# Transformer layer: gated feed-forwards, stick-breaking attention, and gated recurrent mixing

A Trainium2 kernel in Tile, and a series of changes to it. Each change is traced through the code, then its result is given.

The layer loads tiles of up to 128 rows, transposes them on TensorE, normalises them and runs the first feed-forward as seven block products. Each fp32 operand of these products is split into an F32R high and low part, and `products` accumulates three matmul passes per contraction block in PSUM. `early_products` computes products 1 and 2 for the first four weight blocks and parks product 1 and the SiLU of their sum in `pd`, while the remaining tiles arrive and `prep_rest` and `start_weights` build further operands. `first_products` and `Second` then finish the feed-forward, the projections, attention and recurrence follow, and a second feed-forward ends the layer. Pool slots per tag and tracked tile dependencies order the data, and `issue_after` only places instructions on one engine's queue.

## The inputs

The reference program's inputs, by name, type and shape:

~~~text
x_prompt: float32 [1, 1024, 1024]
x_sample: float32 [1, 32, 1024]
cache_sb_k: float32 [1, 1, 1024, 8, 64]
cache_sb_v: float32 [1, 1, 1024, 8, 64]
state_hgrn: float32 [1, 1, 4, 128, 128]
ffn1_norm: float32 [1, 1024]
ffn1_w_in: float32 [1, 1024, 5632]
ffn1_w_out: float32 [1, 2816, 1024]
mix_norm: float32 [1, 1024]
w_in: float32 [1, 1024, 3584]
sb_q_gain: float32 [1, 64]
sb_k_gain: float32 [1, 64]
hg_lb_logits: float32 [2, 512]
sb_out_gain: float32 [1, 64]
hg_out_gain: float32 [1, 128]
w_out: float32 [1, 1024, 1024]
ffn2_norm: float32 [1, 1024]
ffn2_w_in: float32 [1, 1024, 5632]
ffn2_w_out: float32 [1, 2816, 1024]
~~~

## The kernel

This version passes the check below. Parts that the changes do not touch are left out, as marked.

~~~python
from contextlib import ExitStack
import concourse.bass as bass
import concourse.tile as tile
from concourse import mybir
from concourse._compat import with_exitstack
from concourse.masks import make_identity
F32 = mybir.dt.float32
F32R = mybir.dt.float32r
U8 = mybir.dt.uint8
AF = mybir.ActivationFunctionType
ALU = mybir.AluOpType
PSUM = bass.MemoryType.PSUM
DRAM = bass.MemoryType.DRAM
P = 128
D = 1024
KC = D // P
TP = 1024
TS = 32
T = TP + TS
GROUPS = ((0, 384), (384, 768), (768, T))
NG = len(GROUPS)
TG = 384
FF = 2816
FC = FF // P
PAST = 1024
EPS = 1e-6
NEG = -1e30
ENGINES = {mybir.EngineType.PE, mybir.EngineType.Activation, mybir.EngineType.DVE, mybir.EngineType.Pool}
PASSES = ((0, 0), (0, 1), (1, 0))
class Ctx:
    pass
def col(g, pool, name, ap, n):
    t = pool.tile([P, n], F32, name=name)
    g.nc.sync.dma_start(t, ap)
    return t
def first_consts(g, pool, w):
    nc = g.nc
    g.ident = pool.tile([P, P], F32, name="ident")
    make_identity(nc, g.ident)
    g.ones = pool.tile([P, P], F32, name="ones")
    nc.vector.memset(g.ones, 1.0)
    g.eps = pool.tile([P, 1], F32, name="eps")
    nc.vector.memset(g.eps, EPS)
    g.g1 = col(g, pool, "g1", w["ffn1_norm"].rearrange("o (c p) -> p (o c)", p=P), KC)
    g.r = pool.tile([P, T], F32, name="rstd")
    g.mh = pool.tile([P, 1], F32, name="mh")
    nc.vector.memset(g.mh, -0.5)
def more_consts(g, pool, tmp, w):
    nc = g.nc
    g.identr = pool.tile([P, P], F32R, name="identr")
    nc.vector.tensor_copy(g.identr, g.ident)
    g.bd = pool.tile([P, P], F32, name="bd")
# ... lines 53 to 55 left out
    m = tmp.tile([P, P], F32, name="mtmp")
# ... lines 57 to 59 left out
    g.cmask = pool.tile([P, P], F32R, name="cmask")
    nc.vector.tensor_copy(g.cmask, m)
    g.smask = pool.tile([P, TS], F32, name="smask")
# ... lines 63 to 65 left out
    for lv in (1, 2, 4, 8, 16, 32, 64):
        nb = P // (2 * lv)
        f = tmp.tile([P, 64], F32, name="lmtmp", bufs=2)
# ... lines 69 to 75 left out
        u = pool.tile([P, 64], U8, name=f"lmask{lv}")
# ... lines 77 to 80 left out
    def col64(name, ap):
        t = pool.tile([P, 1], F32, name=name)
        for h in range(2):
            nc.sync.dma_start(t[64 * h:64 * h + 64, :], ap.rearrange("o p -> p o"))
        return t
    qg = col64("qg", w["sb_q_gain"])
    g.qg = pool.tile([P, 1], F32, name="qgs")
# ... lines 88 to 93 left out
    mx = pool.tile([P, 4], F32, name="mx")
    nc.vector.tensor_tensor(out=mx, in0=lg[:, 0, :], in1=lg[:, 1, :], op=ALU.max)
    ex = pool.tile([P, 2, 4], F32, name="ex")
# ... lines 97 to 99 left out
    sm = pool.tile([P, 4], F32, name="sm")
    nc.vector.tensor_tensor(out=sm, in0=ex[:, 0, :], in1=ex[:, 1, :], op=ALU.add)
    nc.vector.reciprocal(sm, sm)
    g.lb = pool.tile([P, 4], F32, name="lb")
    nc.vector.tensor_tensor(out=g.lb, in0=ex[:, 0, :], in1=sm, op=ALU.mult)
    g.olb = pool.tile([P, 4], F32, name="olb")
    nc.vector.tensor_scalar(out=g.olb, in0=g.lb, scalar1=-1.0, scalar2=1.0, op0=ALU.mult, op1=ALU.add)
def behind(g, *ins):
    stack = ExitStack()
    for i in ins:
        if i is not None:
            stack.enter_context(g.tc.issue_after(i.ins))
    return stack
def gs(n):
    return slice(*GROUPS[n])
def gw(n):
    return GROUPS[n][1] - GROUPS[n][0]
def split(nc, hi, lo, src):
    nc.scalar.activation(hi, src, AF.Copy)
    return nc.vector.tensor_tensor(out=lo, in0=src, in1=hi, op=ALU.subtract)
class Slabs:
    def __init__(self, g, pool, todo):
        self.g, self.pool, self.todo, self.tiles, self.used, self.later = g, pool, todo, [], 0, []
    def load(self, srcs, on_pool, now=True):
        nc, pool = self.g.nc, self.pool
        raw = pool.tile([P, KC, P], F32, name="wraw", tag="wraw", bufs=2)
# ... lines 126 to 132 left out
        def parts():
            if on_pool:
                nc.gpsimd.tensor_scalar(out=h, in0=r, scalar1=1.0, scalar2=0.0, op0=ALU.mult, op1=ALU.add)
                nc.gpsimd.tensor_tensor(out=l, in0=r, in1=h, op=ALU.subtract)
            else:
                split(nc, h, l, r)
# ... lines 139 to 143 left out
    def ahead(self, n, now=True):
        while len(self.tiles) < min(n, len(self.todo)):
            self.load(*self.todo[len(self.tiles)], now=now)
    def split_next(self):
        self.later.pop(0)()
    def get(self, ahead=1):
        self.ahead(self.used + 1 + ahead)
        self.used += 1
        return self.tiles[self.used - 1]
def exp_ln_tables(g):
    with g.tc.high_priority():
        g.tc.keep_in_program_order(g.nc.scalar.preload_act_table_set("natural_log_exp_and_others"))
def rstd_of(g, r, ms, inv_n):
    nc = g.nc
    nc.scalar.activation(r, ms, AF.Ln, bias=g.eps[:, 0:1], scale=inv_n)
    nc.scalar.activation(r, r, AF.Exp, scale=-0.5)
    return r
CW = (256, 272)
BW = 528
NB = 2
HK = KC // 2
FH = FC // 2
HD = D // 2
def cols(c):
    return slice(0, CW[0]) if c == 0 else slice(CW[0], BW)
def prompt_of(b, c):
    return slice(512 * b + 256 * c, 512 * b + 256 * c + 256)
def block_pieces(a, e):
    edges = sorted({a, e} | {t for t in (512, TP, TP + 16) if a < t < e})
    for p, q in zip(edges, edges[1:]):
        if p >= TP:
            s = p - TP
            yield p, q, (s // 16) * BW + 512 + s % 16
        else:
            yield p, q, (p // 512) * BW + p % 512
PRODUCTS = {1: ("A11", "B11"), 6: ("S2", "T2"), 5: ("S1", "T1"), 7: ("S3", "T3"), 2: ("A12", "B21"),
            3: ("S4", "B22"), 4: ("A22", "T4")}
OPERANDS = ("B11", "B21", "T2", "T1", "T3", "B22", "T4")
def tile_w(pool, shape, nm, tag, bufs):
    return (pool.tile(shape, F32R, name=f"{nm}h", tag=f"{tag}h", bufs=bufs),
            pool.tile(shape, F32R, name=f"{nm}l", tag=f"{tag}l", bufs=bufs))
FIRST_OPERANDS = ("B11", "B21")
EARLY = 4
def operand_tiles(pool, c, names):
    return {o: tile_w(pool, [P, HK, CW[c]], f"{o}{c}", f"{o}{c}", 1) for o in names}
def operand_views(slot, *wanted):
    xs, at = [{}, {}], 0
    for c, names in wanted:
        n = HK * CW[c]
        for o in names:
            xs[c][o] = tuple(slot[:, at + i * n:at + (i + 1) * n].rearrange("p (k w) -> p k w", k=HK) for i in range(2))
            at += 2 * n
    return xs
def scaled(eng, out, x, gain, rr, k):
    eng.scalar_tensor_tensor(out=out, in0=x, scalar=gain[:, k:k + 1], in1=rr, op0=ALU.mult, op1=ALU.mult)
def prep_first(g, xc, rr, gain, xs, dst):
    for h, o in enumerate(FIRST_OPERANDS):
        for k in range(h * HK, h * HK + HK):
            scaled(g.nc.vector, dst[:, k, 0], xc[:, k, 0], gain, rr[:, 0], k)
        split(g.nc, *xs[o], dst[:, h * HK:h * HK + HK, 0, :])
def prep_rest(g, xc, rr, gain, xs, dst):
    nc = g.nc
    for k in range(KC):
        scaled(nc.vector, dst[:, k, 1], xc[:, k, 1], gain, rr[:, 1], k)
    b11, b12 = dst[:, 0:HK, 0, :], dst[:, 0:HK, 1, :]
    b21, b22 = dst[:, HK:KC, 0, :], dst[:, HK:KC, 1, :]
    sub = lambda eng, out, p, q: eng.tensor_tensor(out=out, in0=p, in1=q, op=ALU.subtract)
    sub(nc.vector, b11, b12, b11)
    split(nc, *xs["T1"], b11)
    sub(nc.gpsimd, b12, b22, b12)
    split(nc, *xs["B22"], b22)
    sub(nc.vector, b22, b22, b11)
    split(nc, *xs["T2"], b22)
    split(nc, *xs["T3"], b12)
    sub(nc.vector, b21, b21, b22)
    split(nc, *xs["T4"], b21)
def early_products(g, psp, xs, wts, pd, between=None):
    nc = g.nc
    for j0 in range(0, EARLY, 2):
        for c in range(2):
            w, cc = CW[c], cols(c)
            for j in (j0, j0 + 1):
                tmp = [g.wp.tile([P, CW[1]], F32, name=f"e{i}", tag="xp", bufs=3)[:, 0:w] for i in range(2)]
                for i, p in enumerate((1, 2)):
                    wn, xn = PRODUCTS[p]
                    ps = psp.tile([P, 512], F32, name="bk", tag="bk", bufs=8)[:, 0:w]
                    products(g, ps, wts.get(j, wn), xs[c][xn])
                    if i == 0:
                        nc.scalar.activation(tmp[0], ps, AF.Copy)
                    else:
                        nc.vector.tensor_tensor(out=tmp[1], in0=ps, in1=tmp[0], op=ALU.add)
                        nc.scalar.activation(tmp[1], tmp[1], AF.Silu)
                    nc.scalar.dma_start(pd[:, j, i, cc], tmp[i])
                if c == 0 and j + 1 < EARLY:
                    wts.load_a(j + 1)
                    wts.split_a(j + 1)
            if between is not None:
                between(j0, c)
def products(g, ps, wt, xt):
    for kk in range(HK):
        for n, (x, y) in enumerate(PASSES):
            mm = g.nc.tensor.matmul(ps, wt[x][:, kk, :], xt[y][:, kk, :], start=(kk == 0 and n == 0),
                                    stop=(kk == HK - 1 and n == len(PASSES) - 1))
    return mm
class InWeights:
    def __init__(self, g, pool, w_in):
        self.g, self.pool = g, pool
        self.v = w_in[0].rearrange("(k p) f -> p k f", p=P)
        self.raw, self.a, self.parts = {}, {}, {}
    def load_a(self, j):
        raw = self.g.wp.tile([P, KC, P], F32, name="wraw", tag="wraw", bufs=2)
        self.g.nc.sync.dma_start(raw, self.v[:, :, j * P:(j + 1) * P])
        self.raw[j] = [raw, None]
    def load_b(self, j):
        raw = self.pool.tile([P, KC, P], F32, name="braw", tag="braw", bufs=1)
        self.g.nc.sync.dma_start(raw, self.v[:, :, FF + j * P:FF + (j + 1) * P])
        self.raw[j][1] = raw
    def split_a(self, j):
        t = tile_w(self.g.wp, [P, KC, P], "w", "w", 2)
        split(self.g.nc, *t, self.raw[j][0])
        self.a[j] = t
    def sums(self, j):
        nc, pool = self.g.nc, self.pool
        a, b = self.raw[j]
        a11, a12, a21, a22 = a[:, 0:HK], a[:, HK:KC], b[:, 0:HK], b[:, HK:KC]
        s = {n: pool.tile([P, HK, P], F32, name=f"r{n}", tag="sr", bufs=4) for n in ("S1", "S2", "S3", "S4")}
        tt = nc.gpsimd.tensor_tensor
        tt(out=s["S1"], in0=a21, in1=a22, op=ALU.add)
        tt(out=s["S2"], in0=s["S1"], in1=a11, op=ALU.subtract)
        tt(out=s["S3"], in0=a11, in1=a21, op=ALU.subtract)
        tt(out=s["S4"], in0=a12, in1=s["S2"], op=ALU.subtract)
        s["A22"] = a22
        self.parts[j] = s
    def split(self, j, n):
        t = tile_w(self.pool, [P, HK, P], n, n, 1)
        split(self.g.nc, *t, self.parts[j][n])
        self.parts[j][n] = t
    def get(self, j, n):
        if n in ("A11", "A12"):
            k0 = 0 if n == "A11" else HK
            return [t[:, k0:k0 + HK] for t in self.a[j]]
        return self.parts[j][n]
def out_sums(g, pool, w_out, sd, q, h):
    nc = g.nc
    v = w_out[0].rearrange("(f j p) (e d) -> p j f e d", f=2, p=P, e=2)
    raw = pool.tile([P, 2, 2, 256], F32, name="oraw", tag="oraw", bufs=1)
    for f in range(2):
        nc.sync.dma_start(raw[:, f], v[:, q, f, :, 256 * h:256 * h + 256])
    s = pool.tile([P, 4, 256], F32, name="osum", tag="osum", bufs=1)
    a11, a21, a12, a22 = raw[:, 0, 0], raw[:, 0, 1], raw[:, 1, 0], raw[:, 1, 1]
    tt = nc.gpsimd.tensor_tensor
    tt(out=s[:, 0], in0=a21, in1=a22, op=ALU.add)
    tt(out=s[:, 1], in0=s[:, 0], in1=a11, op=ALU.subtract)
    tt(out=s[:, 2], in0=a11, in1=a21, op=ALU.subtract)
    tt(out=s[:, 3], in0=a12, in1=s[:, 1], op=ALU.subtract)
    nc.sync.dma_start(sd[:, q, :, 256 * h:256 * h + 256], s)
def first_products(g, psp, pool, post, xs, wts, w_out, gd, sd, pd, between=None):
    nc = g.nc
    stored = None
    for j in range(FC):
        gt = post.tile([P, NB, BW], F32, name="gt", tag="gt", bufs=2)
        for c in range(2):
            w, cc = CW[c], cols(c)
            s = {}
            tmp = lambda nm: post.tile([P, CW[1]], F32, name=nm, tag=nm, bufs=1)[:, 0:w]
            add = lambda out, other: nc.vector.tensor_tensor(out=out, in0=ps, in1=other, op=ALU.add)
            order = (1, 2, 6, 5, 7, 3, 4)
            if j < EARLY:
                order = order[2:]
                s["p1"] = tmp("p1")
                nc.sync.dma_start(s["p1"], pd[:, j, 0, cc])
                nc.sync.dma_start(gt[:, 0, cc], pd[:, j, 1, cc])
            for i, p in enumerate(order):
                wn, xn = PRODUCTS[p]
                ps = psp.tile([P, 512], F32, name="bk", tag="bk", bufs=8)[:, 0:w]
                mm = products(g, ps, wts.get(j, wn), xs[c][xn])
                if p == 1:
                    s["p1"] = tmp("p1")
                    nc.scalar.activation(s["p1"], ps, AF.Copy)
                elif p == 2:
                    add(gt[:, 0, cc], s["p1"])
                    nc.scalar.activation(gt[:, 0, cc], gt[:, 0, cc], AF.Silu)
                elif p == 6:
                    s["u2"] = tmp("u2")
                    add(s["u2"], s["p1"])
                elif p == 5:
                    s["u4"] = tmp("u4")
                    add(s["u4"], s["u2"])
                elif p == 7:
                    s["b2"], s["u3"] = tmp("b2"), tmp("u3")
                    add(s["b2"], s["u4"])
                    add(s["u3"], s["u2"])
                elif p == 3:
                    add(gt[:, 1, cc], s["u4"])
                    silu = nc.scalar.activation(gt[:, 1, cc], gt[:, 1, cc], AF.Silu)
                    nc.gpsimd.tensor_tensor(out=gt[:, 1, cc], in0=gt[:, 1, cc], in1=s["b2"], op=ALU.mult)
                else:
                    s["b1"] = tmp("b1")
                    added = add(s["b1"], s["u3"])
                    last = nc.gpsimd.tensor_tensor(out=gt[:, 0, cc], in0=gt[:, 0, cc], in1=s["b1"], op=ALU.mult)
                if j + 1 < FC:
                    if c == 0:
# ... lines 346 to 348 left out
                        elif i == 3:
                            if j + 1 >= EARLY:
                                wts.split_a(j + 1)
                            with behind(g, g.power if j == 0 else None):
                                wts.sums(j + 1)
                    elif wn not in ("A11", "A12"):
                        wts.split(j + 1, wn)
                if c == 1 and p == 5:
                    with behind(g, last, stored):
                        out_sums(g, pool, w_out, sd, j // 2, j % 2)
        stored = nc.sync.dma_start(gd[:, j], gt)
        if j == 1 and between is not None:
            with behind(g, mm, last, stored, added, silu):
                between()
class Second:
    ORDER = (1, 5, 3, 6, 7, 2, 4)
    WEIGHTS = {1: "A11", 2: "A12", 5: "S1", 3: "S4", 6: "S2", 7: "S3", 4: "A22"}
    def __init__(self, g, psp, qpool, ring, pool, w_out, gd, sd, xf, first):
# ... lines 367 to 377 left out
        for n, h, b, pl in (("B11", 0, 0, qpool), ("B12", 0, 1, qpool), ("B22", 1, 1, qpool), ("B21", 1, 0, pool)):
            self.q[n] = pl.tile([P, FH, BW], F32, name=f"q{n}", tag=f"q{n}", bufs=1)
        self.x = pool.tile([P, KC, NB, BW], F32, name="x", tag="x", bufs=1)
        quarter = lambda n, h, b, k, e: (self.q[n][:, k:e], gd[:, FH * h + k:FH * h + e, self.bm[b], :])
        half = lambda d, e: (self.x[:, d:e], xf[:, d:e])
        self.bulk = [[] for _ in self.todo]
        self.moved = nc.sync.dma_start(*quarter("B11", 0, 0, 0, 1))
# ... lines 385 to 394 left out
    def load_w(self, n):
        while len(self.loaded) < n and self.todo:
            p, k0 = self.todo.pop(0)
            e = min(k0 + 2, FH)
            raw = self.g.wp.tile([P, 2, HD], F32, name="oraw2", tag="wraw", bufs=2)
            with self.g.tc.issue_after(self.moved.ins):
                self.moved = self.g.nc.sync.dma_start(raw[:, 0:e - k0], self.src[self.WEIGHTS[p]][:, k0:e])
            for out, src in self.bulk.pop(0):
                with self.g.tc.issue_after(self.moved.ins):
                    self.g.nc.sync.dma_start(out, src)
            self.loaded.append((p, k0, e - k0, raw))
# ... lines 406 to 415 left out
    def operand(self, p):
        return {1: "B11", 2: "B21", 5: "B11", 3: "B22", 6: "B22", 7: "B12", 4: "B21"}[p]
    def sum_t(self, p, k):
        out, a, b = {5: ("B11", "B12", "B11"), 7: ("B12", "B22", "B12"), 6: ("B22", "B22", "B11"),
                     4: ("B21", "B21", "B22")}[p]
        q = self.q
        self.g.nc.gpsimd.tensor_tensor(out=q[out][:, k], in0=q[a][:, k], in1=q[b][:, k], op=ALU.subtract)
    def split_t(self, p, k):
        t = tile_w(self.ring, [P, BW], "t", "t", 2)
        split(self.g.nc, *t, self.q[self.operand(p)][:, k])
        self.t[p, k] = t
    def run(self, on=None):
        g, nc, pool = self.g, self.g.nc, self.pool
        steps = [(p, k) for p in self.ORDER for k in range(FH)]
        sums = {1: 5, 5: 7, 3: 6, 2: 4}
        x = self.x
        s1 = pool.tile([P, HK, BW], F32, name="s1", tag="s1", bufs=1)
        s5 = pool.tile([P, HK, BW], F32, name="s5", tag="s5", bufs=1)
        u2 = pool.tile([P, HK, BW], F32, name="u2", tag="u2", bufs=1)
        banks = None
        def ahead(i):
            if i < len(steps):
                p, k = steps[i]
                if k % 2 == 0:
                    self.split_w()
                self.split_t(p, k)
        ahead(0)
        for i, (p, k) in enumerate(steps):
            ahead(i + 1)
            if k == 0:
                banks = [self.psp.tile([P, 512], F32, name="bk", tag="bk", bufs=8) for _ in range(8)]
            wt, xt = self.wts.pop((p, k)), self.t.pop((p, k))
            for d in range(HK):
                for c in range(2):
                    for n, (a, b) in enumerate(PASSES):
                        nc.tensor.matmul(banks[2 * d + c][:, 0:CW[c]], wt[a][:, d * P:(d + 1) * P], xt[b][:, cols(c)],
                                         start=(k == 0 and n == 0),
                                         stop=(k == FH - 1 and n == len(PASSES) - 1))
                    if k == FH - 1:
                        self.done(p, d, c, banks[2 * d + c][:, 0:CW[c]], s1, s5, u2)
            if p in sums:
                self.sum_t(sums[p], k)
            if on is not None:
                if p in (2, 4):
                    on("k")
                if k == FH - 1:
                    on(f"p{p}")
    def done(self, p, d, c, ps, s1, s5, u2):
        nc = self.g.nc
        b1, b2 = self.bm
        x, cc = self.x, cols(c)
        add = lambda eng, out, a, b: eng.tensor_tensor(out=out, in0=a, in1=b, op=ALU.add)
        lo1, lo2, hi1, hi2 = x[:, d, b1, cc], x[:, d, b2, cc], x[:, HK + d, b1, cc], x[:, HK + d, b2, cc]
        if p == 1:
            nc.scalar.activation(s1[:, d, cc], ps, AF.Copy)
        elif p == 2:
            add(nc.vector, lo1, ps, lo1)
        elif p == 5:
            nc.scalar.activation(s5[:, d, cc], ps, AF.Copy)
            add(nc.gpsimd, lo1, lo1, s1[:, d, cc])
        elif p == 3:
            add(nc.vector, lo2, ps, lo2)
        elif p == 6:
            add(nc.vector, u2[:, d, cc], ps, s1[:, d, cc])
            add(nc.gpsimd, s5[:, d, cc], s5[:, d, cc], u2[:, d, cc])
            add(nc.gpsimd, lo2, lo2, s5[:, d, cc])
            add(nc.gpsimd, hi2, hi2, s5[:, d, cc])
            add(nc.gpsimd, hi1, hi1, u2[:, d, cc])
        elif p == 7:
            add(nc.vector, hi2, ps, hi2)
            add(nc.vector, hi1, ps, hi1)
        else:
            add(nc.vector, hi1, ps, hi1)
def x_rows(w, tt):
    if tt < TP // P:
        return w["x_prompt"][0, tt * P:(tt + 1) * P, :], P
    return w["x_sample"][0], TS
def load_tile(g, w, pool, psp, tt, xcs, rs, spare):
    nc = g.nc
    src, R = x_rows(w, tt)
    xt = pool.tile([P, D], F32, name="xt", tag="xt", bufs=3)
    g.landed = nc.sync.dma_start(xt[0:R], src)
    ss = pool.tile([P, 1], F32, name="ss", tag="ss", bufs=3)
    nc.scalar.activation(spare[0:R], xt[0:R], AF.Square, accum_out=ss[0:R])
    r = pool.tile([P, 1], F32, name="r", tag="r", bufs=3)
    nc.gpsimd.tensor_scalar(out=r[0:R], in0=ss[0:R], scalar1=1.0 / D, scalar2=EPS, op0=ALU.mult, op1=ALU.add)
    g.power = nc.gpsimd.tensor_tensor(out=r[0:R], in0=r[0:R], in1=g.mh[0:R], op=ALU.pow)
    dg = pool.tile([P, P], F32, name="dg", tag="dg", bufs=2)
    nc.vector.tensor_scalar(out=dg[0:R, 0:R], in0=g.ident[0:R, 0:R], scalar1=r[0:R, 0:1], scalar2=None, op0=ALU.mult)
    pr = psp.tile([P, 512], F32, name="bk", tag="bk", bufs=8)
    nc.tensor.matmul(pr[:, 0:R], g.ones[0:R, :], dg[0:R, 0:R], start=True, stop=True)
    if tt < 8:
        b, c, o = tt // 4, (tt % 4) // 2, (tt % 2) * P
        nc.vector.tensor_copy(rs[c][:, b, o:o + P], pr[:, 0:P])
    else:
        nc.vector.tensor_copy(rs[1][:, :, 256:272], pr[:, 0:TS].rearrange("p (b s) -> p b s", b=2))
    for h in range(2):
        pn = psp.tile([P, 4, P], F32, name="bk", tag="bk", bufs=8)
        for k in range(4):
            nc.tensor.transpose(pn[:, k, 0:R], xt[0:R, (4 * h + k) * P:(4 * h + k + 1) * P], g.ident[0:R, 0:R])
        if tt < 8:
            out, src = xcs[c][:, 4 * h:4 * h + 4, b, o:o + P], pn
        else:
            out = xcs[1][:, 4 * h:4 * h + 4, :, 256:272]
            src = pn[:, :, 0:TS].rearrange("p k (b s) -> p k b s", b=2)
        if h == 0:
            nc.scalar.activation(out, src, AF.Copy)
        else:
            nc.vector.tensor_copy(out, src)
class Stream:
    def __init__(self, gen, total, *places):
        self.gen, self.total, self.places, self.done, self.at = gen, total, places, 0.0, places[0]
    def advance(self, cost):
        self.done += cost
        n = len(self.places) - 1
        f = self.done / self.total * n
        i = min(int(f), n - 1)
        self.at = self.places[i] + (f - i) * (self.places[i + 1] - self.places[i])
def merge(*streams):
    live = list(streams)
    while live:
        for s in sorted(live, key=lambda s: s.at):
            try:
                cost = next(s.gen)
            except StopIteration:
                live.remove(s)
                break
            if cost is not None:
                s.advance(cost)
                break
        else:
            raise RuntimeError("all streams wait")
def project_stream(g, psp, xs, jobs):
    nc = g.nc
    later = []
    def run():
        nonlocal later
        later = [r for r in [f() for f in later] if r is not None]
    for gate, evacuate in jobs:
        while not gate():
            yield None
        wt = g.slabs.get()
        for n in range(NG):
            ps = psp.tile([P, 512], F32, name="pp", tag="pp", bufs=2)
# ... lines 560 to 567 left out
            if g.late:
                g.late.pop(0)(psp.tile([P, 512], F32, name="nms", tag="px", bufs=3))
# ... lines 570 to 573 left out
def sb_jobs(g, m, pool, psp, gi, outs):
# ... lines 575 to 578 left out
    def natural(src, n, out_p):
        nb = (min(GROUPS[n][1], TP) - GROUPS[n][0]) // P
        b0 = GROUPS[n][0] // P
        pt = psp.tile([P, 3, P], F32, name="pn", tag="px", bufs=3)
        for b in range(nb):
            nc.tensor.transpose(pt[:, b, :], src(b * P, P), g.ident)
        o = pool.tile([P, 3, P], F32, name="ko", tag="ko", bufs=1)
# ... lines 586 to 589 left out
    def natural_sample(src, out_s):
        pt = psp.tile([P, 3, P], F32, name="pns", tag="px", bufs=3)
        nc.tensor.transpose(pt[0:TS, 0, :], src, g.ident)
        os = g.wp.tile([P, TG], F32, name="kos", tag="xp", bufs=3)[0:TS, 0:P]
        nc.scalar.activation(os, pt[0:TS, 0, :], AF.Copy)
        nc.sync.dma_start(out_s[0, 0, :, hs, :].rearrange("p h d -> p (h d)"), os)
        return os
    def qk(nm, gain):
        def evacuate(n, ps):
            w = gw(n)
            if n == 0:
                setattr(t, nm, pool.tile([P, T], F32, name=nm, tag=nm, bufs=1))
            dst = getattr(t, nm)
            sq = g.wp.tile([P, TG], F32, name="sq", tag="xp", bufs=3)
# ... lines 604 to 606 left out
            def normed():
                with g.tc.high_priority():
                    ms = psp.tile([P, 512], F32, name="pms", tag="px", bufs=3)
# ... lines 610 to 621 left out
    def k_rows(n, dst):
        c0 = GROUPS[n][0]
        natural(lambda c, e: dst[:, c0 + c:c0 + c + e], n, outs["k_p"])
        if n == NG - 1:
            natural_sample(dst[:, TP:T], outs["k_s"])
    def v(n, ps):
        if n == 0:
            t.vT = pool.tile([P, TP], F32, name="vT", tag="vT", bufs=1)
# ... lines 630 to 634 left out
        vs = g.wp.tile([P, TG], F32, name="vs", tag="xp", bufs=3)
# ... lines 636 to 638 left out
        def sample_rows():
            os = natural_sample(vs[:, 0:TS], outs["v_s"])
            nc.sync.dma_start(m.vs[:, gi, :], os)
            t.sample_ready = True
        return [sample_rows]
    def rows(n):
        if n == 0:
            t.V = pool.tile([P, 8, 2, P], F32R, name="V", tag="V", bufs=1)
# ... lines 647 to 653 left out
def dup_q(g, dst, src, h):
    nc = g.nc
    own, oth = (slice(0, 64), slice(64, 128)) if h == 0 else (slice(64, 128), slice(0, 64))
    nc.scalar.activation(dst[own], src[own], AF.Copy)
    nc.vector.tensor_tensor(out=dst[oth], in0=src[own], in1=dst[own], op=ALU.subtract)
def dup_k(g, kh, kl, src, h):
    nc = g.nc
    own, oth = (slice(0, 64), slice(64, 128)) if h == 0 else (slice(64, 128), slice(0, 64))
    nc.scalar.activation(kh[own], src[own], AF.Copy)
    nc.scalar.activation(kh[oth], src[own], AF.Copy)
    nc.vector.tensor_tensor(out=kl[own], in0=src[own], in1=kh[own], op=ALU.subtract)
    nc.vector.tensor_copy(kl[oth], kl[own])
def stick(g, pool, z, rows, w, carry, more, tag="t1", bufs=3):
    nc = g.nc
    t1 = pool.tile([P, 512], F32, name="t1", tag=tag, bufs=bufs)
    t2 = pool.tile([P, 512], F32, name="t2", tag="t2", bufs=2)
# ... lines 670 to 678 left out
    if more:
        left = pool.tile([P, 1], F32, name="left", tag="left", bufs=4)
# ... lines 681 to 683 left out
def combine(g, pool, dst, ps, h, w):
    nc = g.nc
    own, oth = (slice(0, 64), slice(64, 128)) if h == 0 else (slice(64, 128), slice(0, 64))
    t = g.wp.tile([P, TG], F32, name="cmb", tag="xp", bufs=3)
    nc.scalar.activation(t[own, 0:w], ps[oth, 0:w], AF.Copy)
    nc.vector.tensor_tensor(out=dst, in0=ps[own, 0:w], in1=t[own, 0:w], op=ALU.add)
def sb_out_norm(g, pool, psp, o, w, out):
    nc = g.nc
    for c in range(0, w, TG):
        cw = min(TG, w - c)
        sq = g.wp.tile([P, TG], F32, name="sq", tag="xp", bufs=3)
        nc.scalar.activation(sq[:, 0:cw], o[:, c:c + cw], AF.Square)
        yield 1.0
        ms = psp.tile([P, 512], F32, name="pms", tag="px", bufs=3)
# ... lines 698 to 702 left out
def step_cost(w):
    return (w + 256) / 512.0
def attend_parts():
    for h in range(2):
        for p in range(4):
            for a in ((0,) if p < 2 else (512, 0)):
                for i in (2 * p, 2 * p + 1):
                    yield h, p, a, i, min(a + 512, (i + 1) * P)
ATTEND_COST = sum(step_cost(e - a) for _, _, a, _, e in attend_parts()) + 12.0
def attend_stream(g, m, pool, psp, gi, out):
# ... lines 713 to 717 left out
    o = pool.tile([P, TP], F32, name="so", tag="o", bufs=1)
# ... lines 719 to 723 left out
    def transposed(part):
        (h, p, a, i, e), wt = part
        nb = (e - a) // P
        pt = psp.tile([P, 4, P], F32, name="pt", tag="px", bufs=3)
        for b in range(nb):
            nc.tensor.transpose(pt[:, b, :], wt[:, b * P:(b + 1) * P], g.ident)
        if i % 2 == 0:
            tiles[h, p, a] = (pool.tile([P, 4, 2, P], F32R, name="sbh", tag="sbh", bufs=2),
                              pool.tile([P, 4, 2, P], F32R, name="sbl", tag="sbl", bufs=2))
        hi, lo = tiles[h, p, a]
        split(nc, hi[:, 0:nb, i % 2, :], lo[:, 0:nb, i % 2, :], pt[:, 0:nb, :])
    def values(part):
# ... lines 736 to 739 left out
        if first:
            av = psp.tile([P, 2, P], F32, name="av", tag="av", bufs=1)
# ... lines 742 to 761 left out
    for part in attend_parts():
# ... lines 763 to 765 left out
        if h != head:
            head = h
            Q = pool.tile([P, TP], F32R, name="Q", tag="Q", bufs=1)
            KH = pool.tile([P, TP], F32R, name="KH", tag="KH", bufs=1)
            KL = pool.tile([P, TP], F32R, name="KL", tag="KL", bufs=1)
# ... lines 771 to 776 left out
        z = psp.tile([P, 512], F32, name="z", tag="z", bufs=2)
# ... lines 778 to 796 left out
SAMPLE_COST = 10.0
PLACES = (3.3, 6.7, 10.2), (8.0, 13.0), (7.4, 10.0)
PLACES_END = (3.2, 5.8, 8.2), (8.0, 10.5), (7.4, 11.0)
def sample_stream(g, m, pool, psp, gi, ck, cv, out):
# ... lines 801 to 804 left out
    def rows(src, b0):
        raw = pool.tile([P, 4, P], F32, name="craw", tag="craw", bufs=1)
        nc.sync.dma_start(raw, src[0, 0, b0 * P:(b0 + 4) * P, hs, :].rearrange("(b p) h d -> p b (h d)", p=P))
        return raw
    craw = rows(ck, 0)
    vnew = pool.tile([TS, P], F32, name="vnew", tag="vnew", bufs=1)
    nc.sync.dma_start(vnew, m.vs[:, gi, :])
    yield 0.5
    KT = pool.tile([P, T], F32, name="KT", tag="KT", bufs=1)
    for b0 in (0, 4):
        pt = psp.tile([P, 4, P], F32, name="ptc", tag="px", bufs=3)
# ... lines 816 to 821 left out
    qz = pool.tile([P, 64], F32, name="qz", tag="qz", bufs=1)
# ... lines 823 to 828 left out
    wT = pool.tile([P, 8, 64], F32, name="wT", tag="wT", bufs=1)
    wTs = pool.tile([TS, 64], F32, name="wTs", tag="wTs", bufs=1)
    for a, e in ((TP, T), (512, TP), (0, 512)):
        w = e - a
        z = psp.tile([P, 512], F32, name="zsm", tag="z", bufs=2)
# ... lines 834 to 838 left out
        pt = psp.tile([P, 4, 64], F32, name="pts", tag="px", bufs=3)
# ... lines 840 to 847 left out
    avs = psp.tile([P, 2, 256], F32, name="avs", tag="px", bufs=3)
# ... lines 849 to 859 left out
    os = g.wp.tile([P, TG], F32, name="sos", tag="xp", bufs=3)[:, 0:TS]
# ... lines 861 to 867 left out
def hg_jobs(g, m, pool, psp, hh):
# ... lines 869 to 871 left out
    def evac(nm):
        def evacuate(n, ps):
            if n == 0:
                setattr(t, nm, pool.tile([P, T], F32, name=nm, tag="hk" if nm == "hv" else nm, bufs=1))
                if nm == "hv":
                    t.v = pool.tile([P, 9, P], F32, name="hvn", tag="hvn", bufs=1)
# ... lines 878 to 883 left out
            a = pool.tile([P, TG], F32, name="sp", tag="sq", bufs=2)[:, 0:gw(n)]
# ... lines 885 to 887 left out
            if nm == "hf":
                if n == 0:
                    t.k = pool.tile([P, T], F32, name="hk", tag="hk", bufs=1)
# ... lines 891 to 907 left out
    def rows(n, dst):
# ... lines 909 to 911 left out
        pv = psp.tile([P, 3, P], F32, name="pv", tag="px", bufs=3)
# ... lines 913 to 915 left out
        if n == NG - 1:
            pv = psp.tile([P, 3, P], F32, name="pvs", tag="px", bufs=3)
# ... lines 918 to 920 left out
HG_COST = 24.0
def hg_stream(g, m, pool, psp, hh, state, outs, out):
# ... lines 923 to 928 left out
    S0 = pool.tile([P, P], F32, name="S", tag="S", bufs=3)
    nc.sync.dma_start(S0, state[0, 0, hh])
    att = [pool.tile([P, 8, P], F32, name="att", tag="att", bufs=1),
           pool.tile([TS, 1, TS], F32, name="atts", tag="atts", bufs=1)]
    def cs(b, c):
        b0, nch, L = blocks[b]
        return slice(b0 * P + c * L, b0 * P + (c + 1) * L)
    for b, d0 in ((0, 0), (0, 4), (1, 0)):
        _, nch, L = blocks[b]
        dn = min(4, nch)
        pd = psp.tile([P, 4, P], F32, name="pd", tag="px", bufs=3)
# ... lines 940 to 947 left out
    while m_ < P:
        for b, (b0, nch, L) in enumerate(blocks):
# ... lines 950 to 952 left out
            pl = psp.tile([P, 8, 64], F32, name="pl", tag="px", bufs=3)
# ... lines 954 to 957 left out
            W = nch * L
# ... lines 959 to 975 left out
    for b, d0 in ((0, 0), (0, 4), (1, 0)):
        _, nch, L = blocks[b]
        dn = min(4, nch)
        pk = psp.tile([P, 4, P], F32, name="pkT", tag="px", bufs=3)
        for c in range(dn):
            nc.tensor.transpose(pk[0:L, c, :], k[:, cs(b, d0 + c)], g.ident)
        kT = (k[:, d0 * P:(d0 + 4) * P].rearrange("p (c d) -> p c d", d=P) if b == 0
              else pool.tile([TS, 1, P], F32, name="kTs", tag="kTs", bufs=1))
# ... lines 984 to 986 left out
    S = None
    for b, c in [(0, c) for c in range(8)] + [(1, 0)]:
# ... lines 989 to 991 left out
        if b == 1:
            nc.sync.dma_start(outs["s_p"][0, 0, hh], S)
            S = S0
        pu = psp.tile([P, 512], F32, name="pu", tag="px", bufs=3)
        nc.tensor.matmul(pu[:, 0:P], kT[:, c % 4, :], vn, start=True, stop=True)
        Sn = pool.tile([P, P], F32, name="S", tag="S", bufs=3)
# ... lines 998 to 1002 left out
        po = psp.tile([P, 512], F32, name="po", tag="px", bufs=3)
# ... lines 1004 to 1007 left out
        S = Sn
# ... lines 1009 to 1011 left out
    for n in range(NG):
        w = gw(n)
        sq = pool.tile([P, TG], F32, name="sq", tag="sq", bufs=2)
        nc.scalar.activation(sq[:, 0:w], o[:, gs(n)], AF.Square)
        yield 0.5
        ms = psp.tile([P, 512], F32, name="pms", tag="px", bufs=3)
# ... lines 1018 to 1025 left out
MIX_FIRST = (0, 1, 2, 4, 5, 6)
MIX_LAST = (3, 7)
def mix_stream(g, m, psp, xs, mix, xd):
# ... lines 1029 to 1031 left out
    for i, c in enumerate(MIX_FIRST):
        raw = m.sp.tile([P, T], F32, name="mraw", tag=("qn", "kn")[i % 2], bufs=1)
# ... lines 1034 to 1036 left out
    for d in range(KC):
        wt = g.slabs.get()
        for n in range(NG):
            w = gw(n)
            xp = g.wp.tile([P, TG], F32, name="xp", tag="xp", bufs=3)
            nc.sync.dma_start(xp[:, 0:w], xd[:, d, gs(n)])
            ps = psp.tile([P, 512], F32, name="ps", tag="pp", bufs=2)
# ... lines 1044 to 1053 left out
def mix_end(g, m, psp, xs, lts, xf, b):
    nc = g.nc
    for d in range(KC):
        for c in range(2):
            w, x, rr = CW[c], m.x[c], m.rr[c]
            ps = psp.tile([P, 512], F32, name="ps", tag=("z", "pp")[c], bufs=2)
# ... lines 1060 to 1067 left out
            else:
                sq = m.mo.tile([P, CW[1]], F32, name="sq", tag="sq", bufs=4)[:, 0:w]
                nc.scalar.activation(sq, x[:, d, b], AF.Square)
                nc.gpsimd.tensor_tensor(out=rr[:, b], in0=rr[:, b], in1=sq, op=ALU.add)
    for c in range(2):
        w, rr = CW[c], m.rr[c]
        ms = psp.tile([P, 512], F32, name="ms", tag="px", bufs=3)
        nc.tensor.matmul(ms[:, 0:w], g.ones, rr[:, b], start=True, stop=True)
        rstd_of(g, rr[:, b], ms[:, 0:w], 1.0 / D)
def mix_in(g, xs, pool, x, d, b):
# ... lines 1078 to 1092 left out
    else:
        sq = view(pool.tile([P, 512], F32, name="nsq", tag="nsq", bufs=2)[:, 0:w])
        nc.scalar.activation(sq, src, AF.Square)
        nc.gpsimd.tensor_tensor(out=acc, in0=acc, in1=sq, op=ALU.add)
def mix_factor(g, ms, a, e):
    if a == 0:
        exp_ln_tables(g)
    g.nc.tensor.matmul(ms[:, 0:e - a], g.ones, g.r[:, a:e], start=True, stop=True)
    rstd_of(g, g.r[:, a:e], ms[:, 0:e - a], 1.0 / D)
@with_exitstack
def tile_layer(ctx: ExitStack, tc: tile.TileContext, *aps):
# ... lines 1104 to 1109 left out
    const = ctx.enter_context(tc.tile_pool(name="const", bufs=1))
    dram = ctx.enter_context(tc.tile_pool(name="dram", bufs=1, space=DRAM))
    first_consts(g, const, w)
    xd = dram.tile([P, KC, T], F32, name="xd")
    mix = dram.tile([KC, P, T], F32, name="mixd")
    xf = [dram.tile([P, KC, NB, BW], F32, name=f"xf{i}") for i in range(2)]
    gd = [dram.tile([P, FC, NB, BW], F32, name=f"gd{i}") for i in range(2)]
    pd = [dram.tile([P, EARLY, 2, BW], F32, name=f"pd{i}") for i in range(2)]
    sd = [dram.tile([P, FH, 4, HD], F32, name=f"sd{i}") for i in range(2)]
    m = Ctx()
    m.vs = dram.tile([TS, 4, P], F32, name="vsd")
# ... lines 1121 to 1123 left out
    def pool_of(name, side="left", space=None, bufs=1):
        stack = ExitStack()
        kw = dict(space=space) if space is not None else dict(side=side)
        return stack, stack.enter_context(tc.tile_pool(name=name, bufs=bufs, reuse_waits="tile", **kw))
    def slabs_of(w, cols, on_pool):
        v = w[0].rearrange("(k p) f -> p k f", p=P)
        return [([v[:, :, c:c + P]], on_pool) for c in cols]
    sbc, hgc = (512, 0, 1024), (2560, 2048, 1536, 3072)
    mix_cols = list(sbc)
# ... lines 1133 to 1137 left out
    g.wp = ctx.enter_context(tc.tile_pool(name="wp", bufs=2, reuse_waits="tile"))
    g.slabs = Slabs(g, g.wp, slabs_of(w["w_in"], mix_cols, True)
                    + [([wo[:, 0:3, d * P:(d + 1) * P], wo[:, 4:7, d * P:(d + 1) * P]], True) for d in range(KC)])
    def start_weights(wts):
        wts.load_a(0)
        wts.load_b(0)
        wts.sums(0)
        for n in ("S2", "S1", "S3", "S4", "A22"):
            wts.split(0, n)
    def consts():
        with tc.tile_pool(name="ctmp", bufs=1) as tmp:
            more_consts(g, const, tmp, w)
    pst, psp = pool_of("f1p", space=PSUM)
    a1s, a1 = pool_of("f1a", "right")
    x0s, x0p = pool_of("f1x0")
    lds, ldp = pool_of("f1ld")
    c1s, c1p = pool_of("f1c1", "right")
    n0s, n0p = pool_of("f1n0", "right")
    xcs = [ldp.tile([P, KC, NB, CW[0]], F32, name="xc0"), c1p.tile([P, KC, NB, CW[1]], F32, name="xc1")]
    rs = [n0p.tile([P, NB, CW[0]], F32, name="r0"), c1p.tile([P, NB, CW[1]], F32, name="r1")]
    xn0 = n0p.tile([P, KC, NB, CW[0]], F32, name="xn0")
    wts = InWeights(g, a1, w["ffn1_w_in"])
    others = [o for o in OPERANDS if o not in FIRST_OPERANDS]
    xs = [operand_tiles(x0p, 0, FIRST_OPERANDS), operand_tiles(x0p, 1, FIRST_OPERANDS)]
    xs[0].update(operand_tiles(x0p, 0, others))
    spare = xs[0]["T4"][0].rearrange("p k w -> p (k w)")
    load_tile(g, w, ldp, psp, 0, xcs, rs, spare)
    load_tile(g, w, ldp, psp, 1, xcs, rs, spare)
    wts.load_a(0)
    wts.split_a(0)
    prep_first(g, xcs[0], rs[0], g.g1, xs[0], xn0)
    def more_tiles(j0, c):
        if (j0, c) == (0, 0):
            for tt in (2, 3, 8):
                load_tile(g, w, ldp, psp, tt, xcs, rs, spare)
            nc.scalar.dma_start(xf[0][:, :, 0, cols(1)], xcs[1][:, :, 0])
            prep_first(g, xcs[1], rs[1], g.g1, xs[1], xcs[1])
            for tt in (4, 5):
                load_tile(g, w, ldp, psp, tt, xcs, rs, spare)
            nc.scalar.dma_start(xf[0][:, :, :, cols(0)], xcs[0])
        elif (j0, c) == (0, 1):
            for tt in (6, 7):
                load_tile(g, w, ldp, psp, tt, xcs, rs, spare)
            nc.scalar.dma_start(xf[0][:, :, 1, cols(1)], xcs[1][:, :, 1])
            prep_rest(g, xcs[0], rs[0], g.g1, xs[0], xn0)
            with behind(g, g.power, g.landed):
                start_weights(wts)
    early_products(g, psp, xs, wts, pd[0], more_tiles)
# ... lines 1186 to 1188 left out
    xs[1].update(operand_tiles(x1p, 1, others))
    prep_rest(g, xcs[1], rs[1], g.g1, xs[1], xcs[1])
    c1s.close()
    a2s, a2 = pool_of("f1b", "right")
    first_products(g, psp, a2, a2, xs, wts, w["ffn1_w_out"], gd[0], sd[0], pd[0], between=consts)
    for st in (a2s, a1s, x1s, x0s):
        st.close()
    trs, trp = pool_of("f1t", "right")
    fbs, fbp = pool_of("f1f", "right")
    qs, qp = pool_of("f1q")
    sec = Second(g, psp, qp, trp, fbp, w["ffn1_w_out"], gd[0], sd[0], xf[0], 1)
    mx = Ctx()
    todo = []
    def xs_mix(h, k):
        if k in MIX_LAST:
            return mx.b[:, h, MIX_LAST.index(k), :]
        return mx.a[:, h, MIX_FIRST.index(k), :]
    def on1(what):
        if what == "p7":
            qs.close()
            mx.stack, mx.pool = pool_of("xnp")
            mx.a = mx.pool.tile([P, 2, len(MIX_FIRST), T], F32R, name="xs_a", tag="xs_a", bufs=1)
            mx.b = mx.pool.tile([P, 2, len(MIX_LAST), T], F32R, name="xs_b", tag="xs_b", bufs=1)
            todo.extend((d, 0) for d in range(KC))
        elif what == "p2":
            todo.extend((d, 1) for d in range(HK))
        elif what == "k":
            if todo:
                mix_in(g, xs_mix, fbp, sec.x, *todo.pop(0))
    def spill(d0, d1):
        for d in range(d0, d1, HK):
            for b in range(NB):
                nc.sync.dma_start(xd[:, d:d + HK, 512 * b:512 * b + 512], sec.x[:, d:d + HK, b, 0:512])
            for k in range(d, d + HK):
                nc.sync.dma_start(xd[:, k, TP:T].rearrange("p (b s) -> p b s", b=NB), sec.x[:, k, :, 512:BW])
# ... lines 1224 to 1238 left out
    def to_dram(c):
        return lambda a, e, o: nc.sync.dma_start(mix[c, :, a:e], o)
    def to_xs(c):
        def out(a, e, o):
            for p, q, at in block_pieces(a, e):
                split(nc, xs_mix(0, c)[:, at:at + q - p], xs_mix(1, c)[:, at:at + q - p], o[:, p - a:q - a])
        return out
# ... lines 1246 to 1248 left out
    m.qs = m.sp.tile([P, 2, TS], F32, name="m_qs")
    m.ks = m.sp.tile([P, 2, TS], F32, name="m_ks")
# ... lines 1251 to 1265 left out
    def products():
        yield from project_stream(g, psp, xs_mix, jobs)
        m.projected = True
        yield from mix_stream(g, m, psp, xs_mix, mix, xd)
    def attention(gi):
        yield from attend_stream(g, m, m.sp, psp, gi, to_xs(3) if gi == 3 else to_dram(gi))
        finish()
    def sample(gi):
        yield from sample_stream(g, m, m.sp, psp, gi, ck, cv, to_xs(3) if gi == 3 else to_dram(gi))
        finish()
    def finish():
# ... lines 1277 to 1280 left out
        for c in (1, 0):
            m.stacks[c], xp = pool_of(f"xb{c}", "right")
            m.x[c] = xp.tile([P, KC, NB, CW[c]], F32, name=f"x2{c}")
            m.rr[c] = xp.tile([P, NB, CW[c]], F32, name=f"rr{c}")
        m.mos, m.mo = pool_of("mo", "right")
        m.lts = []
        for c in MIX_LAST:
            raw = m.mo.tile([P, KC, P], F32, name="lraw", tag="lraw", bufs=2)
# ... lines 1289 to 1308 left out
    slot = mx.pool.tile([P, n_a], F32R, name="ops_a", tag="xs_a", bufs=1)
# ... lines 1310 to 1317 left out
    slot = mx.pool.tile([P, n_b], F32R, name="ops_b", tag="xs_b", bufs=1)
# ... lines 1319 to 1342 left out
    xsm = yp.tile([P, KC, TS], F32, name="xsm")
    nc.gpsimd.tensor_copy(xsm[:, 0:HK].rearrange("p k (b s) -> p k b s", b=NB), x[:, 0:HK, :, 512:BW])
    nc.gpsimd.tensor_copy(xsm[:, HK:KC].rearrange("p k (b s) -> p k b s", b=NB), x[:, HK:KC, :, 512:BW])
    for tt in range(9):
        rows = P if tt < 8 else TS
        y = yp.tile([P, D], F32, name="y", tag="y", bufs=4)
        for c0 in (0, 4):
            pt = psp.tile([P, 4, P], F32, name="bk", tag="bk", bufs=8)
# ... lines 1351 to 1361 left out
_INS = ["x_prompt", "x_sample", "cache_sb_k", "cache_sb_v", "state_hgrn", "ffn1_norm", "ffn1_w_in",
        "ffn1_w_out", "mix_norm", "w_in", "sb_q_gain", "sb_k_gain", "hg_lb_logits", "sb_out_gain",
        "hg_out_gain", "w_out", "ffn2_norm", "ffn2_w_in", "ffn2_w_out"]
_OUTS = [(1, 1024, 1024), (1, 32, 1024), (1, 1, 1024, 8, 64), (1, 1, 1024, 8, 64), (1, 1, 4, 128, 128),
         (1, 1, 32, 8, 64), (1, 1, 32, 8, 64), (1, 1, 4, 128, 128)]
def kernel(**inputs):
# ... lines 1368 to 1374 left out
    for name in _INS:
        a = _np.ascontiguousarray(inputs[name])
        arrays[f"in_{name}_dram"] = a
        args.append(nc.dram_tensor(f"in_{name}_dram", a.shape, _mybir.dt.from_np(a.dtype),
                                   kind="ExternalInput").ap())
    for i, shape in enumerate(_OUTS):
        args.append(nc.dram_tensor(f"out_{i}_dram", shape, F32, kind="ExternalOutput").ap())
# ... lines 1382 to 1386 left out
~~~

## The check

Each version is built for the chip and then run in the instruction-level simulator with its race detector on. The run must end, and the outputs must be finite and agree with the reference within bounds. A version can fail by a data race (a PSUM bank conflict among them), a semaphore race, a deadlock, NaN or inf, wrong values, a read of memory that it has not written, or a refusal by the build. The simulator fills memory that was never written with NaN and refuses most reads of bytes that still belong to an earlier tile. Tile gives a tile its slot at its first write; tiles of one tag take their slots in the order in which the code first writes them, while other ready work may be reordered; a deadlock over slots is found when the kernel is built.

## Change 1, to the kernel above

~~~diff
--- before.py
+++ after.py
@@ -349,8 +349,7 @@
                         elif i == 3:
                             if j + 1 >= EARLY:
                                 wts.split_a(j + 1)
-                            with behind(g, g.power if j == 0 else None):
-                                wts.sums(j + 1)
+                            wts.sums(j + 1)
                     elif wn not in ("A11", "A12"):
                         wts.split(j + 1, wn)
                 if c == 1 and p == 5:
~~~

The change removes the `issue_after` edge that placed the Pool instructions of `wts.sums(1)` behind the last `g.power`. Two things are to be checked: whether the first writes of the four `sr` tiles of `sums(1)` can get slots without a cycle through Pool's order, and whether `sums(1)` still reads `raw[1]` only after both of its loads have landed.

`start_weights(wts)` is traced under `with behind(g, g.power, g.landed):`, where `g.power` is the `ALU.pow` of tile 7, the last `load_tile` call. The removed edge at `j == 0` named that same instruction. Tag `sr` has `bufs=4`, and `sums(0)` fills all four slots with Pool writes queued behind that `pow`. The first write of `sums(1)`, into `S1`, needs a slot whose `sums(0)` tile is written and fully read, and `S2`, `S3` and `S4` follow in tag order. So `sums(1)` still comes after the `pow`. The readers that free the slots are inside `sums(0)` or are the `wts.split(0, n)` calls, which write unused one-slot tags and need nothing of `sums(1)`. No circle closes.

`sums` takes `a, b = self.raw[j]`, tiles filled by `dma_start` in `load_a` and `load_b`. Those reads are tracked and wait for each load's completion; the Trainium skill's page "DMA: Bandwidth & Descriptors" says the full 16 means all data landed. The removed edge carried no such wait, so both loads are still awaited.

Verdict: it passes the check.

Result: the version passed the check.

## Change 2, to the kernel above

~~~diff
--- before.py
+++ after.py
@@ -233,7 +233,7 @@
                     else:
                         nc.vector.tensor_tensor(out=tmp[1], in0=ps, in1=tmp[0], op=ALU.add)
                         nc.scalar.activation(tmp[1], tmp[1], AF.Silu)
-                    nc.scalar.dma_start(pd[:, j, i, cc], tmp[i])
+                    nc.sync.dma_start(pd[:, j, i, cc], tmp[i])
                 if c == 0 and j + 1 < EARLY:
                     wts.load_a(j + 1)
                     wts.split_a(j + 1)
~~~

The change issues the `pd` stores of `early_products` from the sync queue instead of the scalar queue. Two things are to be checked: whether the sync queue's order of these stores and the `wraw` and `xt` loads leaves no cyclic wait over the `xp` slots, and whether the reads of `pd` in `first_products` wait until the stores have landed.

In code order, for the printed call, the sync queue holds the stores of `j` 0, `load_a(1)`, the stores of `j` 1, `load_a(2)` and five `xt` loads. Then come the `c` 1 stores of both, two `xt` loads, `load_a(0)`, `load_b(0)`, the stores of `j` 2 and `load_a(3)`. A store waits for its Copy or Silu, whose matmuls use weights loaded above it. Tag `xp` has three slots, each freed by a store above and, for `tmp[0]`, also by the add into `tmp[1]`, which is above too. `load_a(2)` needs the slot freed by `split_a(0)`, and the second `load_a(0)` the one freed by `split_a(1)`. An `xt` load waits for an earlier tile's Square and transposes. Only `split_a(2)` waits on later lines, the `j` 0 products at `c` 1, which free a `w` slot. It sits on ScalarE and VectorE, where ready work may pass it, and `load_a(3)` stands below those products. No wait closes a circle.

`pd` is a tracked DRAM tile, and `first_products` reads the same `pd[:, j, i, cc]` slices. The Trainium skill's page "DMA: Bandwidth & Descriptors" says one queue does not order two DMAs. The tracked dependency makes each read wait for the store's completion.

Verdict: it passes the check.

Result: the version passed the check.

## Change 3, to the kernel above

~~~diff
--- before.py
+++ after.py
@@ -1166,23 +1166,19 @@
     wts.load_a(0)
     wts.split_a(0)
     prep_first(g, xcs[0], rs[0], g.g1, xs[0], xn0)
-    def more_tiles(j0, c):
-        if (j0, c) == (0, 0):
-            for tt in (2, 3, 8):
-                load_tile(g, w, ldp, psp, tt, xcs, rs, spare)
-            nc.scalar.dma_start(xf[0][:, :, 0, cols(1)], xcs[1][:, :, 0])
-            prep_first(g, xcs[1], rs[1], g.g1, xs[1], xcs[1])
-            for tt in (4, 5):
-                load_tile(g, w, ldp, psp, tt, xcs, rs, spare)
-            nc.scalar.dma_start(xf[0][:, :, :, cols(0)], xcs[0])
-        elif (j0, c) == (0, 1):
-            for tt in (6, 7):
-                load_tile(g, w, ldp, psp, tt, xcs, rs, spare)
-            nc.scalar.dma_start(xf[0][:, :, 1, cols(1)], xcs[1][:, :, 1])
+    for tt in (2, 3, 8, 4, 5, 6, 7):
+        load_tile(g, w, ldp, psp, tt, xcs, rs, spare)
+    nc.scalar.dma_start(xf[0][:, :, 0, cols(1)], xcs[1][:, :, 0])
+    prep_first(g, xcs[1], rs[1], g.g1, xs[1], xcs[1])
+    nc.scalar.dma_start(xf[0][:, :, :, cols(0)], xcs[0])
+    nc.scalar.dma_start(xf[0][:, :, 1, cols(1)], xcs[1][:, :, 1])
+    def amid(j0, c):
+        if (j0, c) == (0, 1):
             prep_rest(g, xcs[0], rs[0], g.g1, xs[0], xn0)
+        elif (j0, c) == (2, 0):
             with behind(g, g.power, g.landed):
                 start_weights(wts)
-    early_products(g, psp, xs, wts, pd[0], more_tiles)
+    early_products(g, psp, xs, wts, pd[0], amid)
     n0s.close()
     lds.close()
     x1s, x1p = pool_of("f1x1")
~~~

The change traces all remaining `load_tile` calls, the `xf[0]` stores and the second `prep_first` before `early_products`, and moves `start_weights` to step (2, 0). Two things are to be checked: whether every write to `spare` precedes `prep_rest`'s write of `xs[0]["T4"]`, and whether the `wraw` slots can be granted in the new order of `load_a` calls without a deadlock.

`spare` is `xs[0]["T4"][0]`, viewed as 4 × 256 = 1024 columns, and only the `AF.Square` in `load_tile` writes through that name. Tiles 0 and 1 are loaded first, then the new loop loads 2, 3, 8, 4, 5, 6 and 7, so all nine Squares are written before `early_products`. `prep_rest` for `xs[0]` runs at `(0, 1)` inside it and writes `T4` there. The write-after-write dependency keeps its `split` behind the Squares, and the later `prep_rest` writes `xs[1]["T4"]`, another tile. The operand stays intact for product 4.

Tag `wraw` has two slots, and the calls now run `load_a(0)`, `load_a(1)`, `load_a(2)`, `load_a(3)`, then `load_a(0)` again at `(2, 0)`. The third load takes the slot that `split_a(0)` frees, the fourth the one from `split_a(1)`, the fifth the one from `split_a(2)`. That last split needs one of two `w` slots, freed by the `j` 0 products, whose `c` 1 half precedes `(2, 0)`. Those products read operands from `prep_first`, and none reads a `start_weights` result. `split_a(2)` stands above that `c` 1 half, but it sits on ScalarE and VectorE, where ready work may pass it. Every `wraw` grant rests on work traced before its load.

Verdict: it passes the check.

Result: the version passed the check.
